# A change to a kernel

A Trainium2 kernel in Tile for eight cores. Each change is traced through the code before it is run; then its result is given, and at the end why.

## The inputs

From the reference program:

~~~python
D_MODEL = 1024
BATCH = 1
SEQ = 512
DEPTH = 1
DEC_BATCH = 1
DEC_SEQ = 512
PAST_LEN = 128
N_HEADS = 8
QK_NOPE_DIM = 128
QK_ROPE_DIM = 64
QK_HEAD_DIM = QK_NOPE_DIM + QK_ROPE_DIM
V_HEAD_DIM = 128
Q_LORA_RANK = 384
KV_LORA_RANK = 256
ATTN_WIDTH = N_HEADS * V_HEAD_DIM
CONV_WIDTH = D_MODEL
CONV_KERNEL = 31
CONV_PAD = (CONV_KERNEL - 1) // 2
ROPE_THETA = 10000.0
Q_BLOCK = 128
EPS = 1e-6
SPLIT_SIZES = (Q_LORA_RANK, KV_LORA_RANK, QK_ROPE_DIM, ATTN_WIDTH, 2 * CONV_WIDTH, CONV_WIDTH, D_MODEL, D_MODEL)
D_IN = Q_LORA_RANK + KV_LORA_RANK + QK_ROPE_DIM + ATTN_WIDTH + 2 * CONV_WIDTH + CONV_WIDTH + D_MODEL + D_MODEL
kernel_name = "hybrid_mla_conformer_gated_encoder"
_drawn_inputs = setup_float32
def setup_float32(seed: int = 0) -> dict:
    key = jax.random.key(0)
    ks = jax.random.split(key, 20)
    f32 = jnp.float32
    def w(k, shape, fan_in):
        return jax.random.normal(k, shape, f32) * (fan_in ** -0.5)
    def gain(k, shape):
        return 1.0 + 0.02 * jax.random.normal(k, shape, f32)
    return {
        "x_prompt": jax.random.normal(ks[0], (BATCH, SEQ, D_MODEL), f32),
        "x_sample": jax.random.normal(ks[1], (DEC_BATCH, DEC_SEQ, D_MODEL), f32),
        "norm_g": gain(ks[2], (DEPTH, D_MODEL)),
        "w_in": w(ks[3], (DEPTH, D_MODEL, D_IN), D_MODEL),
        "q_lora_g": gain(ks[4], (DEPTH, Q_LORA_RANK)),
        "w_uq": w(ks[5], (DEPTH, Q_LORA_RANK, N_HEADS * QK_HEAD_DIM), Q_LORA_RANK),
        "kv_lora_g": gain(ks[6], (DEPTH, KV_LORA_RANK)),
        "w_ukv": w(ks[7], (DEPTH, KV_LORA_RANK, N_HEADS * (QK_NOPE_DIM + V_HEAD_DIM)), KV_LORA_RANK),
        "q_head_g": gain(ks[8], (DEPTH, QK_HEAD_DIM)),
        "k_head_g": gain(ks[9], (DEPTH, QK_HEAD_DIM)),
        "w_o_attn": w(ks[10], (DEPTH, ATTN_WIDTH, D_MODEL), ATTN_WIDTH),
        "dw_kernel": w(ks[11], (DEPTH, CONV_KERNEL, CONV_WIDTH), CONV_KERNEL),
        "dw_bias": 0.02 * jax.random.normal(ks[12], (DEPTH, CONV_WIDTH), f32),
        "conv_ln_g": gain(ks[13], (DEPTH, CONV_WIDTH)),
        "conv_ln_b": 0.02 * jax.random.normal(ks[14], (DEPTH, CONV_WIDTH), f32),
        "w_pw2": w(ks[15], (DEPTH, CONV_WIDTH, D_MODEL), CONV_WIDTH),
        "w_out": w(ks[16], (DEPTH, D_MODEL, D_MODEL), D_MODEL),
    }
def setup_float32(seed=0):
    import zlib
    import numpy as np
    out = dict(_drawn_inputs(seed))
    spreads = {}
    factors = {'norm_g': 8.0,
     'q_lora_g': 8.0,
     'kv_lora_g': 8.0,
     'q_head_g': 8.0,
     'k_head_g': 8.0,
     'dw_bias': 25.884,
     'conv_ln_g': 37.222,
     'conv_ln_b': 38.838}
    for name, (base, spread) in spreads.items():
        noise = np.random.default_rng([zlib.crc32(name.encode()), seed]).standard_normal(out[name].shape)
        drawn = base * np.exp(spread * noise) if base else spread * noise
        out[name] = __import__('jax').numpy.asarray(drawn.astype(out[name].dtype))
    for name, factor in factors.items():
        out[name] = (out[name] * factor).astype(out[name].dtype)
    return out
def setup_inputs():
    return {k: jnp.asarray(v).astype(jnp.bfloat16) for k, v in setup_float32(0).items()}
~~~

## The kernel

This version passes the check below.

~~~python
import contextlib
import math
import numpy as np
import ml_dtypes
import concourse.bass as bass
from concourse.libnrt import PhysicalAddress, get_dma_mask_from_physical, physical_to_logical_core_id
from concourse import mybir
BF = mybir.dt.bfloat16
F32 = mybir.dt.float32
F16 = mybir.dt.float16
I32 = mybir.dt.int32
AF = mybir.ActivationFunctionType
OP = mybir.AluOpType
AX = mybir.AxisListType
ABH = ("core_a", "core_b", "hbm")
GROUPS = [list(range(8))]
EPS = 1e-6
def input_shard_spec():
    return {
        "x_prompt": (None, ABH, None),
        "x_sample": (None, ABH, None),
        "w_uq": (None, None, ABH),
        "w_ukv": (None, None, ABH),
        "dw_kernel": (None, None, ABH),
        "dw_bias": (None, ABH),
    }
def _consts():
    b = ml_dtypes.bfloat16
    mask = np.zeros((128, 32), np.float32)
    for p in range(128):
        mask[p, p % 32] = 0.5
    sel = np.zeros((32, 4, 8), np.float32)
    for s in range(4):
        for i in range(8):
            sel[4 * i + s, s, i] = 1.0
    selp = np.zeros((128, 32), np.float32)
    selp[:32] = sel.reshape(32, 32)
    cb = np.concatenate([mask, selp], axis=1).astype(b)
    half = 32
    inv = 1.0 / (10000.0 ** (np.arange(half, dtype=np.float32) / np.float32(half)))
    ang = np.arange(512, dtype=np.float32)[None, :] * inv.astype(np.float32)[:, None]
    c, s = np.cos(ang).astype(np.float32), np.sin(ang).astype(np.float32)
    ct = np.concatenate([c, c, -s, s], axis=0).astype(np.float16)
    return cb, ct
def kernel(tc, ins, outs):
    nc = tc.nc
    cb_np, ct_np = _consts()
    cb_d = nc.inline_tensor(cb_np, name="cb_const")
    ct_d = nc.inline_tensor(ct_np, name="ct_const")
    w_in = ins["w_in"]
    E = mybir.EngineType
    with tc.sbuf_pool(name="sb", bufs=1) as sb, tc.psum_pool(name="ps", bufs=8) as psp, tc.sbuf_pool(name="tf", bufs=4) as tf, tc.sbuf_pool(name="ab", bufs=3) as ab:
        with contextlib.ExitStack() as order:
            order.enter_context(tc.manual_schedule(engines={E.PE, E.SP, E.DVE, E.Activation}))
            _body(tc, nc, ins, outs, w_in, cb_d, ct_d, sb, psp, tf, ab)
def _body(tc, nc, ins, outs, w_in, cb_d, ct_d, sb, psp, tf, ab):
    def T(name, shape, dt=BF, tag=None):
        return sb.tile(shape, dt, name=name, tag=tag or name)
    def F(name, shape):
        return tf.tile(shape, F32, name=name, tag="f")
    def PS(name):
        return psp.tile([128, 512], F32, name=name, tag="b")
    mm = nc.tensor.matmul
    sp, act, dve, pool = nc.sync, nc.scalar, nc.vector, nc.gpsimd
    wz = T("wz", [128, 512], tag="junk")
    dve.memset(wz[:], 0.0)
    wps = PS("wps")
    for _ in range(6):
        mm(wps[:], lhsT=wz[:, 0:128], rhs=wz[:], start=True, stop=True)
    xs = [T(f"xs{s}", [128, 512]) for s in range(2)]
    for s in range(2):
        sp.dma_start(out=xs[s][:], in_=ins[("x_prompt", "x_sample")[s]][0].rearrange("t (h d) -> (t h) d", h=2))
    pair = T("pair", [128, 64, 2])
    dve.memset(pair[:], 0.0)
    fold = T("fold", [128, 2, 64])
    dve.memset(fold[:], 0.0)
    identt = T("identt", [128, 128])
    dve.memset(identt[:], 0.0)
    for b in range(2):
        pool.affine_select(
            out=pair[:].rearrange("p a b -> p b a"), in_=pair[:].rearrange("p a b -> p b a"), compare_op=OP.not_equal, fill=1.0 / 1024,
            base=-b, pattern=[[0, 2], [-2, 64]], channel_multiplier=1)
    pool.affine_select(out=fold[:], in_=fold[:], compare_op=OP.not_equal, fill=1.0, base=0, pattern=[[-1, 2], [-2, 64]], channel_multiplier=1)
    pool.affine_select(out=identt[:], in_=identt[:], compare_op=OP.not_equal, fill=1.0, base=0, pattern=[[-1, 128]], channel_multiplier=1)
    ident = identt[:]
    gn = T("gn", [8, 128])
    cb = T("cb", [128, 64])
    mask = cb[:, 0:32]
    sel = cb[0:32, 32:64]
    wlat = [T(f"wlat{h}", [128, 4, 768], tag=f"R{h}") for h in range(2)]
    def rows(b, cols):
        return w_in[0, :, cols].rearrange("(j b p) e -> b p j e", j=2, b=4)[b]
    def load_lat(b, lo, hi, at):
        sp.dma_start(out=wlat[b // 2][:, 2 * (b % 2) : 2 * (b % 2) + 2, at : at + hi - lo], in_=rows(b, slice(lo, hi)))
    load_lat(0, 384, 704, 384)
    sp.dma_start(out=gn[:], in_=ins["norm_g"][0].rearrange("(c p) -> c p", p=128))
    for b in range(1, 4):
        load_lat(b, 384, 704, 384)
    for b in range(2):
        load_lat(b, 0, 384, 0)
    dwk = T("dwk", [32, 128])
    dve.memset(dwk[:], 0.0)
    gl = T("gl", [2, 128])
    glq = T("glq", [128, 3])
    gr = T("gr", [2, 128])
    gh = T("gh", [3, 128])
    gln = T("gln", [16, 128])
    pid = nc.sync.partition_id()
    def load_cols(t, col, n):
        sp.dma_start(out=t[:], in_=w_in[0, :, bass.ds(col, n)].rearrange("(c p) e -> p c e", p=128))
    wcab = T("wcab", [128, 8, 2, 128])
    def load_glu(b, gs=(1, 0)):
        for g in gs:
            sp.dma_start(out=wcab[:, 2 * b : 2 * b + 2, g, :], in_=rows(b, bass.ds(pid * 128 + 1728 + 1024 * g, 128)))
    load_glu(0, (1,))
    sp.dma_start(out=cb[:], in_=cb_d[:, :])
    eps1 = T("eps1", [128, 1], F32)
    dve.memset(eps1[:], EPS)
    warm = T("warm", [128, 1], F32)
    act.activation(warm[:], eps1[:], AF.Sqrt)
    ones = T("ones", [128, 128])
    dve.memset(ones[:], 1.0)
    halfm = T("halfm", [128, 128])
    dve.memset(halfm[:], 0.5)
    eps192 = T("eps192", [128, 1], F32)
    dve.memset(eps192[:], 192.0 * EPS)
    junk = T("junk2", [128, 2, 512], tag="sqkn")
    ssa = [T(f"ssa{s}", [128, 1]) for s in range(2)]
    ssd = [T(f"ssd{s}", [128, 1]) for s in range(2)]
    stdx = T("stdx", [128, 2], F32)
    rx = T("rx", [128, 2], F32)
    dx = [T(f"dx{s}", [128, 128]) for s in range(2)]
    gps = PS("gps")
    order = nc.allow_low_precision(reason="quarter-row sums of squares go to the PE")
    order.__enter__()
    for s in range(2):
        act.activation(junk[:, s, 0:256], xs[s][:, 0:256], AF.Square, accum_out=ssa[s][:])
        dve.scalar_tensor_tensor(out=junk[:, s, 256:512], in0=xs[s][:, 256:512], scalar=1.0, in1=xs[s][:, 256:512], op0=OP.mult, op1=OP.mult, accum_out=ssd[s][:])
    dve.tensor_copy(gl[:, 0:1], fold[0:2, 0, 0:1])
    dve.tensor_copy(glq[:, 0:1], fold[:, 0, 0:1])
    dve.tensor_copy(gr[:, 0:1], fold[0:2, 0, 0:1])
    pool.dma_start(out=glq[:], in_=ins["q_lora_g"][0].rearrange("(p c) -> p c", p=128))
    pool.dma_start(out=gl[:], in_=ins["kv_lora_g"][0].rearrange("(c p) -> c p", p=128))
    pool.dma_start(out=dwk[0:31, :], in_=ins["dw_kernel"][0])
    for i, g in enumerate(("q_head_g", "k_head_g")):
        pool.dma_start(out=gr[i : i + 1, 0:64], in_=ins[g][0][128:192].unsqueeze(0))
    order.__exit__(None, None, None)
    for s in range(2):
        for k, t in enumerate((ssa, ssd)):
            mm(gps[:, 8 + s : 9 + s], lhsT=pair[:].rearrange("p a b -> p (a b)"), rhs=t[s][:], start=k == 0, stop=k == 1)
    Gn = T("Gn", [128, 8], F32)
    mm(gps[:, 0:8], lhsT=gn[:], rhs=ident[0:8, 0:8], start=True, stop=True)
    for _ in range(2):
        mm(wps[:], lhsT=wz[:, 0:128], rhs=wz[:], start=True, stop=True)
    act.activation(stdx[:], gps[:, 8:10], AF.Sqrt, bias=eps1[:])
    dve.reciprocal(rx[:], stdx[:])
    for s in range(2):
        dve.tensor_scalar(dx[s][:], fold[:].rearrange("p h t -> p (h t)"), rx[:, s : s + 1], None, op0=OP.mult)
    dve.tensor_copy(Gn[:], gps[:, 0:8])
    for h in range(2):
        act.copy(wlat[h][:, :, 704:736], wlat[h][:, :, 672:704])
        act.copy(wlat[h][:, :, 736:768], wlat[h][:, :, 640:672])
    hown = [T(f"hown{b}", [128, 2, 128]) for b in range(4)]
    hall = [T(f"hall{b}", [128, 2, 8, 128]) for b in range(4)]
    tps = [PS(f"tp{b}") for b in range(4)]
    for s in range(2):
        for b in range(4):
            mm(tps[b][:, s * 128 : s * 128 + 128], lhsT=xs[s][:, b * 128 : b * 128 + 128], rhs=dx[s][:], start=True, stop=True)
    for b in range(4):
        n = 1 if b == 0 else 2
        for h in range(0, 2, n):
            dve.tensor_tensor(
                out=hown[b][:, h : h + n, :].rearrange("p h (s t) -> p h s t", s=2),
                in0=tps[b][:, 0:256].rearrange("p (s h t) -> p h s t", s=2, h=2)[:, h : h + n],
                in1=Gn[:].rearrange("p (h b) -> p b h", h=2)[:, b, h : h + n].unsqueeze(2).unsqueeze(3).to_broadcast([128, n, 2, 64]), op=OP.mult)
        if b == 0:
            dve.tensor_copy(wcab[0:1, 0, 0, 0:1], hown[0][0:1, 0, 0:1])
    load_glu(0, (0,))
    load_glu(1)
    upad = T("upad", [128, 2, 544])
    dve.memset(upad[:], 0.0)
    wga = T("wga", [128, 8, 128])
    wukv = T("wukv", [128, 2, 256])
    wuq3 = T("wuq3", [128, 3, 192])
    wuqr = T("wuqr", [128, 3, 128])
    ct = T("ct", [128, 512], F16)
    wgc = T("wgc", [128, 8, 128])
    wmg = [T(f"wmg{k}", [128, 8, 128]) for k in range(2)]
    lk, stL, lq = PS("lk"), PS("stL"), PS("lq")
    sqL = T("sqL", [128, 5, 128])
    stdL = T("stdL", [128, 2, 128], F32)
    rL = T("rL", [128, 2, 128], F32)
    lat = [T("latk", [128, 3, 128]), T("latq", [128, 3, 128])]
    la = [T("lak", [128, 8, 3, 128], tag="R2"), T("laq", [128, 8, 3, 128], tag="R3")]
    def latmm(pt, base, cs):
        for c in cs:
            for b in range(3):
                mm(pt[:, b * 128 : b * 128 + 128],
                   lhsT=wlat[c // 4][:, c % 4, slice(b, 384, 3) if pt is lq else slice(base + b * 128, base + b * 128 + 128)],
                   rhs=hown[c // 2][:, c % 2, :], start=c == 0 and b == 0, stop=c == 7 and b == 2)
    for c in (0, 2):
        latmm(lk, 384, (c, c + 1))
        latmm(lq, 0, (c, c + 1))
    act.copy(hown[1][0:1, 0, 0:1], hown[1][0:1, 0, 0:1])
    def hallsend(bs):
        with tc.collective(replica_groups=GROUPS, shared_outs=[hall[b][:] for b in bs], sems=2, stream=f"h{bs[0]}") as cc:
            incs = [cc.remote_dma_broadcast_einops(hall[b][:], hown[b][:], remote_sem=cc.sems[k], repeat="R p c t -> S p c R t") for k, b in enumerate(bs)]
            for k, b in enumerate(bs):
                cc.wait_inc(cc.sems[k], incs[k], acquire=[hall[b][:]])
    hallsend((0, 1))
    dve.tensor_copy(wlat[1][0:1, 0, 0:1], hown[1][0:1, 0, 0:1])
    for b in range(2, 4):
        load_lat(b, 0, 384, 0)
    load_glu(2, (1,))
    for i, g in enumerate(("q_head_g", "k_head_g")):
        sp.dma_start(out=gh[i : i + 1, :], in_=ins[g][0][0:128].unsqueeze(0))
    sp.dma_start(out=gh[2:3, :], in_=ins["dw_bias"][0].rearrange("(c p) -> c p", p=128))
    load_glu(2, (0,))
    sp.dma_start(out=gln[0:8, :], in_=ins["conv_ln_g"][0].rearrange("(c p) -> c p", p=128))
    sp.dma_start(out=gln[8:16, :], in_=ins["conv_ln_b"][0].rearrange("(c p) -> c p", p=128))
    latmm(lk, 384, range(4, 8))
    act.activation(sqL[:, 3:5, :], lk[:, 0:256], AF.Square)
    act.copy(lat[0][:, 2, :], lk[:, 256:384])
    GL = T("GL", [128, 5], F32)
    pa = [PS(f"pa{h}") for h in range(2)]
    pb = [PS(f"pb{h}") for h in range(2)]
    def convmm(b, ws=(0, 1)):
        for i in ws:
            pp = (pb, pa)[i]
            for c in (2 * b, 2 * b + 1):
                for h in range(2):
                    mm(pp[h][:], lhsT=wcab[:, c, 1 - i, :], rhs=hall[b][:, c % 2, 4 * h : 4 * h + 4, :], start=c == 0, stop=c == 7)
    convmm(0, (0,))
    for b in range(2):
        mm(stL[:, 128:256], lhsT=ones[:], rhs=sqL[:, 3 + b, :], start=b == 0, stop=b == 1)
    convmm(0, (1,))
    act.activation(stdL[:, 1, :], stL[:, 128:256], AF.Sqrt, scale=1.0 / 256, bias=eps1[:])
    act.copy(hown[2][0:1, 0, 0:1], hown[2][0:1, 0, 0:1])
    dve.reciprocal(rL[:, 1, :], stdL[:, 1, :])
    dve.tensor_copy(wcab[0:1, 6, 1, 0:1], rL[0:1, 1, 0:1])
    load_glu(3)
    dve.tensor_copy(gr[:, 64:96], gr[:, 32:64])
    dve.tensor_copy(gr[:, 96:128], gr[:, 0:32])
    convmm(1)
    kps = PS("kps")
    mm(kps[:, 34:36], lhsT=gl[:], rhs=ident[0:2, 0:2], start=True, stop=True)
    mm(kps[:, 32:34], lhsT=gr[:], rhs=ident[0:2, 0:2], start=True, stop=True)
    mm(kps[:, 64:67], lhsT=gh[:], rhs=ident[0:3, 0:3], start=True, stop=True)
    mm(kps[:, 96:128], lhsT=dwk[:], rhs=ident[0:32, 0:32], start=True, stop=True)
    for s in range(4):
        for j in range(4):
            mm(kps[32 * s : 32 * s + 32, j * 8 : j * 8 + 8], lhsT=dwk[:, 32 * j : 32 * j + 32], rhs=sel[:, s * 8 : s * 8 + 8],
               start=True, stop=True, tile_position=(0, 32 * s))
    kcol = T("kcol", [128, 32])
    dve.tensor_copy(kcol[:], kps[:, 0:32])
    dve.tensor_copy(hown[3][0:1, 0, 0:1], hown[3][0:1, 0, 0:1])
    dve.tensor_copy(wga[0:1, 0, 0:1], hown[3][0:1, 0, 0:1])
    load_cols(wga, pid * 128 + 704, 128)
    sp.dma_start(out=wukv[:], in_=ins["w_ukv"][0].rearrange("(c p) e -> p c e", p=128))
    dve.tensor_copy(GL[:, 3:5], kps[:, 34:36])
    dve.tensor_copy(GL[:, 0:3], glq[:])
    for b in range(2):
        dve.scalar_tensor_tensor(
            out=lat[0][:, b, :], in0=lk[:, b * 128 : b * 128 + 128], scalar=GL[:, 3 + b : 4 + b],
            in1=rL[:, 1, :], op0=OP.mult, op1=OP.mult)
    hallsend((2, 3))
    taps = T("taps", [128, 3], F32)
    dve.tensor_scalar(taps[:], kps[:, 124:127], 0.5, None, op0=OP.mult)
    GR = T("GR", [128, 2], F32)
    dve.tensor_copy(GR[:], kps[:, 32:34])
    GH = T("GH", [128, 19], F32)
    dve.tensor_copy(GH[:, 0:3], kps[:, 64:67])
    gqk = T("gqk", [128, 1], F32)
    dve.tensor_mul(gqk[:], GH[:, 0:1], GH[:, 1:2])
    bias_c = GH[:, 2:3]
    Wt = T("Wt", [128, 32, 32])
    dve.tensor_tensor(
        out=Wt[:], in0=kcol[:].unsqueeze(2).to_broadcast([128, 32, 32]),
        in1=mask.unsqueeze(1).to_broadcast([128, 32, 32]), op=OP.mult)
    dve.tensor_copy(lat[0][0:1, 0, 0:1], lat[0][0:1, 0, 0:1])
    latmm(lq, 0, range(4, 8))
    act.activation(sqL[:, 0:3, :], lq[:, 0:384], AF.Square)
    convmm(2, (0,))
    for b in range(3):
        mm(stL[:, 0:128], lhsT=ones[:], rhs=sqL[:, b, :], start=b == 0, stop=b == 2)
    mm(kps[:, 67:83], lhsT=gln[:], rhs=ident[0:16, 0:16], start=True, stop=True)
    act.activation(stdL[:, 0, :], stL[:, 0:128], AF.Sqrt, scale=1.0 / 384, bias=eps1[:])
    dve.tensor_copy(wuq3[0:1, 0, 0:1], stdL[0:1, 0, 0:1])
    sp.dma_start(out=wuq3[:], in_=ins["w_uq"][0].rearrange("(p c) e -> p c e", p=128))
    dve.tensor_copy(ct[0:1, 0:1], stdL[0:1, 0, 0:1])
    sp.dma_start(out=ct[:], in_=ct_d[:, :])
    dve.reciprocal(rL[:, 0, :], stdL[:, 0, :])
    for b in range(3):
        dve.scalar_tensor_tensor(
            out=lat[1][:, b, :], in0=lq[:, b * 128 : b * 128 + 128], scalar=GL[:, b : b + 1],
            in1=rL[:, 0, :], op0=OP.mult, op1=OP.mult)
    dve.tensor_scalar(GH[:, 3:19], kps[:, 67:83], 0.25, None, op0=OP.mult)
    f2 = lambda ap: ap.rearrange("p b t -> p (b t)")
    with tc.collective(replica_groups=GROUPS, shared_outs=[t[:] for t in la], sems=2, stream="lat") as cc:
        incs = [cc.remote_dma_broadcast_einops(
            la[i][:].rearrange("p r b t -> p r (b t)"), f2(lat[i][:]), remote_sem=cc.sems[i], repeat="R p f -> S p R f") for i in range(2)]
        for i in range(2):
            cc.wait_inc(cc.sems[i], incs[i], acquire=[la[i][:]])
    convmm(2, (1,))
    convmm(3)
    tb = F("tb", [128, 2, 512])
    for h in range(2):
        act.activation(tb[:, h, :], pb[h][:], AF.Tanh, scale=0.5)
    v4 = lambda ap, s: ap.rearrange("p (r s t) -> p r s t", r=4, s=2)[:, :, s, :]
    for s in range(2):
        for h in range(2):
            dve.scalar_tensor_tensor(
                out=upad[:, s, 15 + 256 * h : 15 + 256 * h + 256].rearrange("p (r t) -> p r t", r=4),
                in0=v4(tb[:, h, :], s), scalar=1.0, in1=v4(pa[h][:], s), op0=OP.add, op1=OP.mult)
    U = T("U", [128, 4, 2, 540])
    for j in range(4):
        dve.tensor_copy(U[0:32, j, :, :], upad[32 * j : 32 * j + 32, :, 0:540])
    ckv = T("ckv", [128, 2, 2, 512])
    pool.tensor_copy(ckv[:, 0, :, :].rearrange("p b (r t) -> p b r t", r=8), la[0][:, :, 0:2, 0:64].rearrange("p r b t -> p b r t"))
    for j in range(4):
        for s in range(1, 4):
            eng = (sp, pool)[(3 * j + s) % 2]
            eng.dma_start(out=U[32 * s : 32 * s + 32, j, :, :], in_=upad[32 * j : 32 * j + 32, :, s : s + 540])
    prod = [T(f"prod{s}", [128, 3, 512], F32, tag=f"R{s}") for s in range(2)]
    acc = T("acc", [128, 2, 512], F32, tag="t1")
    def tap(s, k):
        act.activation(prod[s][:, k, :], upad[:, s, 28 + k : 540 + k], AF.Copy, scale=taps[:, k : k + 1])
    def tapsum(s):
        pool.tensor_add(acc[:, s, :], prod[s][:, 0, :], prod[s][:, 1, :])
        pool.tensor_add(acc[:, s, :], acc[:, s, :], prod[s][:, 2, :])
    Tq = T("Tq", [128, 512], F32)
    Tk = T("Tk", [128, 512], F32)
    ga = T("ga", [128, 1024])
    pg = [PS(f"pg{h}") for h in range(2)]
    def gamm(h, cs=range(8)):
        for c in cs:
            mm(pg[h][:], lhsT=wga[:, c // 2 + 4 * (c % 2), :], rhs=hall[c // 2][:, c % 2, 4 * h : 4 * h + 4, :], start=c == 0, stop=c == 7)
    tga = F("tga", [128, 2, 512])
    def gatn(h):
        act.activation(tga[:, h, :], pg[h][:], AF.Tanh, scale=0.5)
    def gael(h):
        dve.scalar_tensor_tensor(out=ga[:, h * 512 : h * 512 + 512], in0=tga[:, h, :], scalar=1.0, in1=pg[h][:], op0=OP.add, op1=OP.mult)
    gamm(0)
    gcs = T("gcs", [128, 8, 128])
    gc = T("gc", [128, 8, 128])
    mgs = T("mgs", [128, 8, 2, 128], F16)
    mg = T("mg", [128, 8, 2, 128], F16)
    gp = {}
    def gmm(w, key, h, cs):
        if (key, h) not in gp:
            gp[(key, h)] = PS(f"pm{key}_{h}")
        for c in cs:
            mm(gp[(key, h)][:], lhsT=w[:, c // 2 + 4 * (c % 2), :], rhs=hall[c // 2][:, c % 2, 4 * h : 4 * h + 4, :], start=c == 0, stop=c == 7)
    def gcunit(h):
        gmm(wgc, "c", h, range(8))
        pp = gp[("c", h)]
        t = ab.tile([128, 512], F32, name="gt", tag="gt")
        act.activation(t[:], pp[:], AF.Tanh, scale=0.5)
        if h:
            att_s(2)
            ln1()
            ln2(0)
            ln2(1)
            return t, pp
        gcel(h, t, pp)
    def gcel(h, t, pp):
        dve.scalar_tensor_tensor(out=f2(gcs[:, 4 * h : 4 * h + 4, :]), in0=t[:], scalar=1.0, in1=pp[:], op0=OP.add, op1=OP.mult)
    def mghalf(n):
        k, h, q = n // 4, n // 2 % 2, n % 2
        gmm(wmg[k], f"m{k}", h, range(4 * q, 4 * q + 4))
    def mga(n):
        k, h = n // 2, n % 2
        act.activation(mgs[:, 4 * h : 4 * h + 4, k, :], gp[(f"m{k}", h)][:].rearrange("p (r t) -> p r t", r=4), AF.Tanh, scale=0.5)
    def gcsend():
        with tc.collective(replica_groups=GROUPS, shared_outs=[gc[:]], sems=1, stream="gc") as cc:
            n = cc.remote_dma_broadcast_einops(gc[:], gcs[:], remote_sem=cc.sems[0], rearrange="R p S f -> S p R f")
            cc.wait_inc(cc.sems[0], n, acquire=[gc[:]])
    def mgsend():
        with tc.collective(replica_groups=GROUPS, shared_outs=[mg[:]], sems=1, stream="mg") as cc:
            n = cc.remote_dma_broadcast_einops(
                mg[:].rearrange("p r b t -> p r (b t)"), mgs[:].rearrange("p r b t -> p r (b t)"),
                remote_sem=cc.sems[0], rearrange="R p S f -> S p R f")
            cc.wait_inc(cc.sems[0], n, acquire=[mg[:]])
    cvs = T("cvs", [128, 8, 2, 64])
    cvr = T("cvr", [128, 8, 128])
    cvp = {}
    def dwconv(s, ts=range(7)):
        if s not in cvp:
            cvp[s] = PS(f"cv{s}")
        cv = cvp[s]
        for i in ts:
            for j in range(4):
                mm(cv[32 * j : 32 * j + 32, :], lhsT=Wt[:, j * 8 + i, :], rhs=U[:, j, s, 4 * i : 4 * i + 512],
                   start=i == 0, stop=i == 6, tile_position=(0, 32 * j))
        if 6 not in ts:
            return
        dve.scalar_tensor_tensor(
            out=cvs[:, :, s, :], in0=cv[:].rearrange("p (r t) -> p r t", r=8), scalar=bias_c,
            in1=acc[:, s, :].rearrange("p (r t) -> p r t", r=8), op0=OP.add, op1=OP.add)
    def cvsend():
        with tc.collective(replica_groups=GROUPS, shared_outs=[cvr[:]], sems=1, stream="cv") as cc:
            n = cc.remote_dma_broadcast_einops(
                cvr[:], cvs[:].rearrange("p r s t -> p r (s t)"), remote_sem=cc.sems[0], rearrange="R p S f -> S p R f")
            cc.wait_inc(cc.sems[0], n, acquire=[cvr[:]])
    kn = T("kn", [128, 2, 512])
    kr = T("kr", [128, 2, 512])
    qn = T("qn", [128, 2, 512])
    qr = T("qr", [128, 2, 512])
    V = T("V", [128, 2, 4, 128])
    kA = T("kA", [128, 2, 512])
    kAs = T("kAs", [128, 2, 512])
    rks = T("rks", [128, 8], F32)
    rkd = nc.dram_tensor("rk_scratch", [1024], F32, kind="Internal")
    sqkr = T("sqkr", [128, 2, 512])
    sqkn = T("sqkn", [128, 2, 512])
    sqq = T("sqq", [128, 2, 512])
    sqr = T("sqr", [128, 2, 512])
    rk = F("rk", [128, 2, 512])
    v3 = lambda ap: ap.rearrange("p (r t) -> p r t", r=8)
    lkv = lambda b, s: la[0][:, :, b, s * 64 : s * 64 + 64]
    lqv = lambda b, s: la[1][:, :, b, s * 64 : s * 64 + 64]
    for s in range(2):
        act.activation(v3(sqkr[:, s, :]), lkv(2, s), AF.Square)
    gatn(0)
    gael(0)
    pk = {}
    qs = PS("qs")
    for s in range(2):
        pk[s] = PS(f"pk{s}")
        for c in range(2):
            mm(v3(pk[s][:]), lhsT=wukv[:, c, 0:128], rhs=lkv(c, s), start=c == 0, stop=c == 1)
        act.activation(sqkn[:, s, :], pk[s][:], AF.Square)
    tap(0, 0)
    tap(0, 1)
    tap(0, 2)
    tap(1, 0)
    tapsum(0)
    dve.tensor_copy(wuqr[:, :, 0:64], wuq3[:, :, 128:192])
    dve.tensor_copy(wuqr[:, :, 64:96], wuq3[:, :, 160:192])
    dve.tensor_copy(wuqr[:, :, 96:128], wuq3[:, :, 128:160])
    dve.tensor_scalar(Tk[:], ct[:], GR[:, 1:2], None, op0=OP.mult)
    dve.tensor_scalar(Tq[:], ct[:], GR[:, 0:1], None, op0=OP.mult)
    gamm(1, range(4))
    def qmm(s):
        pq = PS(f"pq{s}")
        for c in range(3):
            mm(v3(pq[:]), lhsT=wuq3[:, c, 0:128], rhs=lqv(c, s), start=c == 0, stop=c == 2)
        act.activation(sqq[:, s, :], pq[:], AF.Square)
        act.activation(qn[:, s, :], pq[:], AF.Copy, scale=gqk[:])
        pqr = PS(f"pqr{s}")
        for c in range(3):
            mm(v3(pqr[:]), lhsT=wuqr[:, c, :], rhs=lqv(c, s), start=c == 0, stop=c == 2)
        act.activation(sqr[:, s, :], pqr[:], AF.Square)
        dve.tensor_tensor(out=qr[:, s, :], in0=pqr[:], in1=Tq[:], op=OP.mult)
    def stats(base, sa, sbb):
        for s in range(2):
            for b in range(4):
                col = base + s * 4 + b
                mm(qs[:, col : col + 1], lhsT=sa[:, s, b * 128 : b * 128 + 128], rhs=ones[:, 0:1], start=True, stop=False)
                mm(qs[:, col : col + 1], lhsT=sbb[:, s, b * 128 : b * 128 + 128], rhs=halfm[:, 0:1], start=False, stop=True)
    ss8 = T("ss8", [128, 16], F32)
    rst8 = T("rst8", [128, 16], F32)
    u8 = T("u8", [128, 16], F32)
    sclq = rst8[:, 0:8]
    def newton8(o):
        v, r, u = ss8[:, o : o + 8], rst8[:, o : o + 8], u8[:, o : o + 8]
        dve.tensor_scalar(v, qs[:, o : o + 8], 192.0 * EPS, None, op0=OP.add)
        dve.tensor_scalar(r.bitcast(I32), v.bitcast(I32), -0.5, 1597463007.0, op0=OP.mult, op1=OP.add)
        for _ in range(2):
            dve.scalar_tensor_tensor(out=u, in0=r, scalar=-0.5, in1=v, op0=OP.mult, op1=OP.mult)
            dve.tensor_mul(u, u, r)
            dve.scalar_tensor_tensor(out=r, in0=u, scalar=1.5, in1=r, op0=OP.add, op1=OP.mult)
    R192 = math.sqrt(192.0)
    stats(8, sqkn, sqkr)
    gamm(1, range(4, 8))
    gatn(1)
    newton8(8)
    dve.tensor_scalar(rks[:], rst8[:, 8:16], R192, None, op0=OP.mult)
    sp.dma_start(out=rkd[:].rearrange("(b t) -> t b", t=128), in_=rks[:])
    def kAmul(s):
        dve.tensor_tensor(out=v3(kA[:, s, :]), in0=lkv(2, s), in1=v3(Tk[:]), op=OP.mult)
        for h in range(2):
            sp.dma_start(out=kAs[64 * h : 64 * h + 64, s, :], in_=kA[64 * (1 - h) : 64 * (1 - h) + 64, s, :])
    kAmul(0)
    kAmul(1)
    for s in range(2):
        sp.dma_start(out=rk[:, s, :], in_=rkd[512 * s : 512 * s + 512].unsqueeze(0).to_broadcast([128, 512]))
    load_cols(wgc, pid * 128 + 3776, 128)
    for k in range(2):
        load_cols(wmg[k], pid * 128 + 4800 + 1024 * k, 128)
    qmm(0)
    gael(1)
    qmm(1)
    tap(1, 1)
    tap(1, 2)
    tapsum(1)
    pool.tensor_copy(ckv[:, 1, :, :].rearrange("p b (r t) -> p b r t", r=8), la[0][:, :, 0:2, 64:128].rearrange("p r b t -> p b r t"))
    def ksum(s):
        dve.tensor_add(kA[:, s, :], kA[:, s, :], kAs[:, s, :])
    def kfin(s):
        dve.tensor_tensor(out=kn[:, s, :], in0=pk[s][:], in1=rk[:, s, :], op=OP.mult)
        dve.tensor_tensor(out=kr[:, s, :], in0=kA[:, s, :], in1=rk[:, s, :], op=OP.mult)
    def vmm(s):
        pv = PS(f"pv{s}")
        for kc in range(4):
            for c in range(2):
                mm(pv[:, kc * 128 : kc * 128 + 128], lhsT=ckv[:, s, c, kc * 128 : kc * 128 + 128],
                   rhs=wukv[:, c, 128:256], start=c == 0, stop=c == 1)
        act.copy(V[:, s, :, :], pv[:])
    ats = [T(f"ats{s}", [128, 8, 64]) for s in range(2)]
    PTt, Pt, St, dgt, smt, nbt = {}, {}, {}, {}, {}, {}
    def att_s(i):
        s, b = divmod(i, 4)
        St[i] = S = PS(f"S{i}")
        mm(S[:], lhsT=qn[:, s, b * 128 : b * 128 + 128], rhs=kn[:, s, :], start=True, stop=False)
        mm(S[:], lhsT=qr[:, s, b * 128 : b * 128 + 128], rhs=kr[:, s, :], start=False, stop=True)
        mx = ab.tile([128, 1], F32, name="mx", tag="mx")
        dve.reduce_max(mx[:], S[:], axis=AX.X)
        nb = ab.tile([128, 1], F32, name="nb", tag="nb")
        dve.tensor_scalar(nb[:], mx[:], sclq[:, i : i + 1], -1.0, op0=OP.mult, op1=OP.mult)
        nbt[i] = nb
    def att_e(i):
        S, nb = St[i], nbt[i]
        P = ab.tile([128, 512], BF, name="P", tag="P")
        sm = ab.tile([128, 1], F32, name="sm", tag="sm")
        act.activation(P[:], S[:], AF.Exp, bias=nb[:], scale=sclq[:, i : i + 1], accum_out=sm[:])
        Pt[i], smt[i] = P, sm
    def att_d(i):
        rs = ab.tile([128, 1], F32, name="rs", tag="rs")
        dve.reciprocal(rs[:], smt[i][:])
        dg = ab.tile([128, 128], BF, name="dg", tag="dg")
        dve.tensor_scalar(dg[:], ident, rs[:], 0.5, op0=OP.mult, op1=OP.mult)
        dgt[i] = dg
    def att_t(i, eng):
        s, b = divmod(i, 4)
        if b == 0:
            PTt[s] = T(f"PT{s}", [128, 4, 512], tag=("ckv", "U")[s])
        pt = PS(f"pt{i}")
        for kc in range(4):
            mm(pt[:, kc * 128 : kc * 128 + 128], lhsT=Pt[i][:, kc * 128 : kc * 128 + 128], rhs=dgt[i][:], start=True, stop=True)
        o, ii = PTt[s][:, :, b * 128 : b * 128 + 128], pt[:].rearrange("p (k q) -> p k q", k=4)
        if eng is act:
            act.copy(o, ii)
        else:
            dve.tensor_copy(o, ii)
    def att_v(s):
        po = PS(f"po{s}")
        for kc in range(4):
            mm(po[:], lhsT=V[:, s, kc, :], rhs=PTt[s][:, kc, :], start=kc == 0, stop=kc == 3)
        return po
    def att_o(s, po):
        dve.tensor_tensor(
            out=ats[s][:], in0=po[:].rearrange("p (r t) -> p r t", r=8),
            in1=ga[:].rearrange("p (r s t) -> p r s t", r=8, s=2)[:, :, s, :], op=OP.mult)
    ksum(0)
    dwconv(0)
    kfin(0)
    dwconv(1)
    cvsend()
    stats(0, sqq, sqr)
    newton8(0)
    vmm(0)
    att_s(0)
    att_e(0)
    wpw = T("wpw", [128, 8, 1024])
    wo = T("wo", [128, 8, 1024])
    wout = [T(f"wout{b}", [128, 2, 1024], tag=f"R{b}") for b in range(4)]
    def late(t, name, flag):
        for h in range(2):
            dve.tensor_copy(t[0:1, 4 * h, 0:1], flag)
        for h in range(2):
            sp.dma_start(out=t[:, 4 * h : 4 * h + 4, :], in_=ins[name][0, h * 512 : h * 512 + 512, :].rearrange("(c p) e -> p c e", p=128))
    late(wpw, "w_pw2", cvs[0:1, 0, 1, 0:1])
    xc = T("xc", [128, 8, 128], tag="sqkn")
    z = T("z", [128, 8, 128], tag="sqq")
    zw = T("zw", [128, 1024], tag="sqr")
    cvo = T("cvo", [128, 8, 128], tag="sqkr")
    mex = T("mex", [128, 256])
    sqc = T("sqc", [128, 8, 128], tag="junk")
    lns = T("lns", [128, 6], F32)
    lhl = T("lhl", [128, 2])
    zt = F("zt", [128, 8, 128])
    st = {}
    def ln0():
        act.activation(sqc[:], cvr[:], AF.Square)
    def ln1():
        st["pln"] = pln = PS("pln")
        for k, t in enumerate((cvr, sqc)):
            for r in range(8):
                mm(pln[:, k : k + 1], lhsT=t[:, r, :], rhs=ones[:, 0:1], start=r == 0, stop=r == 7)
    def ln2(part):
        pln = st["pln"]
        mean, nv, y, u = [lns[:, k : k + 1] for k in range(4)]
        if part == 0:
            dve.tensor_scalar(mean, pln[:, 0:1], 1.0 / 1024, None, op0=OP.mult)
            dve.scalar_tensor_tensor(out=nv, in0=mean, scalar=0.5, in1=mean, op0=OP.mult, op1=OP.mult)
            dve.scalar_tensor_tensor(out=nv, in0=pln[:, 1:2], scalar=-0.5 / 1024, in1=nv, op0=OP.mult, op1=OP.add)
        elif part == 1:
            dve.tensor_copy(lhl[:, 0:1], mean)
            dve.tensor_scalar(nv, nv, 0.0, -0.5 * EPS, op0=OP.min, op1=OP.add)
            dve.tensor_scalar(y.bitcast(I32), nv.bitcast(I32), -0.5, 519526879.0, op0=OP.mult, op1=OP.add)
        else:
            o = lhl[:, 1:2] if part == 3 else y
            dve.scalar_tensor_tensor(out=u, in0=y, scalar=y, in1=nv, op0=OP.mult, op1=OP.mult)
            dve.scalar_tensor_tensor(out=o, in0=u, scalar=1.5, in1=y, op0=OP.add, op1=OP.mult)
    def ln3():
        plb = PS("plb")
        for k in range(2):
            mm(plb[:, k * 128 : k * 128 + 128], lhsT=lhl[:, k : k + 1].to_broadcast([128, 128]), rhs=ident, start=True, stop=True)
        dve.tensor_copy(mex[:], plb[:, 0:256])
    def ln4(k):
        dve.tensor_tensor(out=xc[:], in0=(cvr, xc)[k][:], in1=mex[:, k * 128 : k * 128 + 128].unsqueeze(1).to_broadcast([128, 8, 128]), op=(OP.subtract, OP.mult)[k])
    def ln5(rs):
        for r in rs:
            (pool if r >= 5 else dve).tensor_scalar(z[:, r, :], xc[:, r, :], GH[:, 3 + r : 4 + r], GH[:, 11 + r : 12 + r], op0=OP.mult, op1=OP.add)
    def ln5b(h):
        act.activation(zt[:, 4 * h : 4 * h + 4, :], z[:, 4 * h : 4 * h + 4, :], AF.Tanh, scale=2.0)
    def ln6():
        dve.scalar_tensor_tensor(out=zw[:], in0=f2(zt[:]), scalar=1.0, in1=f2(z[:]), op0=OP.add, op1=OP.mult)
    def ln7():
        dve.tensor_tensor(out=f2(cvo[:]), in0=zw[:], in1=f2(gc[:]), op=OP.mult)
    t1 = T("t1", [128, 8, 128], F32)
    atr = [T(f"atr{s}", [128, 8, 64]) for s in range(2)]
    merged = [T(f"merged{s}", [128, 8, 64]) for s in range(2)]
    xres = [T(f"xres{s}", [128, 512]) for s in range(2)]
    yct = {}
    def yc(hb, ms=range(4)):
        if hb not in yct:
            yct[hb] = PS(f"yc{hb}")
        yp = yct[hb]
        for m in ms:
            mb = hb * 4 + m
            for c in range(8):
                mm(yp[:, m * 128 : m * 128 + 128], lhsT=wpw[:, c, mb * 128 : mb * 128 + 128], rhs=cvo[:, c, :], start=c == 0, stop=c == 7)
        if 3 not in ms:
            return
        dve.scalar_tensor_tensor(
            out=t1[:, 4 * hb : 4 * hb + 4, :], in0=mg[:, 4 * hb : 4 * hb + 4, 1, :], scalar=1.0,
            in1=yp[:].rearrange("p (m t) -> p m t", m=4), op0=OP.add, op1=OP.mult)
    def atsend(s):
        with tc.collective(replica_groups=GROUPS, shared_outs=[atr[s][:]], sems=1, stream=f"at{s}") as cc:
            n = cc.remote_dma_broadcast_einops(
                atr[s][:], ats[s][:], remote_sem=cc.sems[0], rearrange="R p S f -> S p R f")
            cc.wait_inc(cc.sems[0], n, acquire=[atr[s][:]])
    def ya(s, hbs=range(2)):
        for hb in hbs:
            t2 = F("t2", [128, 4, 64])
            n = 2 if s else 4
            for m in range(0, 4, n):
                yp = PS(f"ya{s}{hb}{m}")
                for i in range(n):
                    mb = hb * 4 + m + i
                    for c in range(8):
                        mm(yp[:, i * 64 : i * 64 + 64], lhsT=wo[:, c, mb * 128 : mb * 128 + 128], rhs=atr[s][:, c, :], start=c == 0, stop=c == 7)
                dve.scalar_tensor_tensor(
                    out=t2[:, m : m + n, :], in0=mg[:, 4 * hb + m : 4 * hb + m + n, 0, s * 64 : s * 64 + 64], scalar=1.0,
                    in1=yp[:, 0 : n * 64].rearrange("p (m t) -> p m t", m=n), op0=OP.add, op1=OP.mult)
                dve.tensor_add(merged[s][:, 4 * hb + m : 4 * hb + m + n, :], t1[:, 4 * hb + m : 4 * hb + m + n, s * 64 : s * 64 + 64], t2[:, m : m + n, :])
    fin = [[T(f"fin{s}{n}", [128, 256]) for n in range(2)] for s in range(2)]
    fall = [[T(f"fall{s}{n}", [128, 8, 256], tag=f"hall{2 * s + n}") for n in range(2)] for s in range(2)]
    fps = {}
    def outmm(s, n, q):
        if (s, n) not in fps:
            fps[(s, n)] = PS(f"fp{s}{n}")
        fp = fps[(s, n)]
        for c in range(4 * q, 4 * q + 4):
            for h in range(2):
                mm(fp[64 * h : 64 * h + 64, 0:256], lhsT=merged[s][:, c, :], rhs=wout[c // 2][:, c % 2, h * 512 + n * 256 : h * 512 + n * 256 + 256],
                   start=c == 0, stop=c == 7, tile_position=(0, 64 * h))
        if q:
            dve.scalar_tensor_tensor(out=fin[s][n][:], in0=fp[:, 0:256], scalar=0.5, in1=xres[s][:, n * 256 : n * 256 + 256], op0=OP.mult, op1=OP.add)
    def outsend():
        pieces = [(s, n) for s in range(2) for n in range(2)]
        flat = [fall[s][n][:] for s, n in pieces]
        with tc.collective(replica_groups=GROUPS, shared_outs=flat, sems=4, stream="out") as cc:
            for arm in tc.SwitchCoreId([mybir.EngineType.Pool, mybir.EngineType.SP, mybir.EngineType.Activation], n=256):
                phys = int(arm) % 128
                me = arm.logical % 8
                chip = {physical_to_logical_core_id(p, arm.node_id_4): p for p in range(phys - phys % 8, phys - phys % 8 + 8)}
                root = chip[arm.logical - me]
                dst = PhysicalAddress.from_phys(root, node_id=arm.node_id_4)
                if me:
                    for k, (s, n) in enumerate(pieces):
                        cc.remote_dma(
                            fall[s][n][:, me, :], fin[s][n][:], remote_sem=cc.sems[k], pid=dst.pnc, routing_id=dst.rid,
                            dma_engine_mask=get_dma_mask_from_physical(phys, root))
                else:
                    cc.wait_entry_barrier(synchronizes=flat)
                    total = sum(get_dma_mask_from_physical(p, root).bit_count() for p in chip.values() if p != root)
                    for k, (s, n) in enumerate(pieces):
                        cc.wait_inc(cc.sems[k], total, acquire=[fall[s][n][:]])
                    for s, n in pieces:
                        rows = outs[s][0].rearrange("(r t) d -> t r d", t=64)
                        for h in range(2):
                            cols = slice(h * 512 + n * 256, h * 512 + n * 256 + 256)
                            pool.dma_start(out=rows[:, 0, cols], in_=fin[s][n][h * 64 : h * 64 + 64, :])
                            (act if s and h else sp).dma_start(out=rows[:, 1:8, cols], in_=fall[s][n][h * 64 : h * 64 + 64, 1:8, :])
    att_s(1)
    att_e(1)
    att_d(0)
    att_d(1)
    gcunit(0)
    ln0()
    ksum(1)
    kfin(1)
    vmm(1)
    def step(i, hook=None):
        if i + 1 < 8:
            att_d(i + 1)
        if i + 2 < 8:
            att_s(i + 2)
        if hook:
            hook()
        att_t(i, act)
        if i + 2 < 8:
            att_e(i + 2)
    gc1 = gcunit(1)
    att_t(0, act)
    att_e(2)
    def loadwout(b, flag):
        dve.tensor_copy(wout[b][0:1, 0, 0:1], flag)
        sp.dma_start(out=wout[b][:], in_=ins["w_out"][0, b * 256 : b * 256 + 256, :].rearrange("(c p) e -> p c e", p=128))
    mghalf(0)
    def h1():
        ln2(2)
        gcel(1, *gc1)
        ln2(3)
    step(1, h1)
    gcsend()
    late(wo, "w_o_attn", gcs[0:1, 7, 0:1])
    mghalf(1)
    step(2)
    mga(0)
    mghalf(2)
    ln3()
    ln4(0)
    step(3, lambda: ln4(1))
    ln5(range(0, 8))
    loadwout(0, mgs[0:1, 0, 0, 0:1])
    loadwout(1, mgs[0:1, 0, 0, 0:1])
    mghalf(3)
    mga(1)
    mghalf(4)
    ln5b(0)
    ln5b(1)
    def h4():
        po0 = att_v(0)
        ln6()
        ln7()
        att_o(0, po0)
    step(4, h4)
    atsend(0)
    mghalf(5)
    mga(2)
    att_d(6)
    att_s(7)
    att_t(5, act)
    att_e(7)
    mghalf(6)
    mghalf(7)
    mga(3)
    yc(0, (0, 1))
    step(6)
    mgsend()
    loadwout(2, mgs[0:1, 7, 1, 0:1])
    loadwout(3, mgs[0:1, 7, 1, 0:1])
    for s in range(2):
        dve.tensor_copy(xres[s][0:1, 0:1], mgs[0:1, 7, 1, 0:1])
        for h in range(2):
            sp.dma_start(out=xres[s][64 * h : 64 * h + 64, :], in_=ins[("x_prompt", "x_sample")[s]][0, :, h * 512 : h * 512 + 512])
    yc(0, (2, 3))
    yc(1)
    step(7)
    ya(0, (0,))
    att_o(1, att_v(1))
    atsend(1)
    ya(0, (1,))
    outmm(0, 0, 0)
    outmm(0, 1, 0)
    outmm(0, 0, 1)
    outmm(0, 1, 1)
    ya(1)
    outmm(1, 0, 0)
    outmm(1, 0, 1)
    outmm(1, 1, 0)
    outmm(1, 1, 1)
    outsend()
~~~

## The check

Each version is built for the chip and then run in the instruction-level simulator with its race detector on. The run must end, and the outputs must be finite and agree with the reference within bounds. A version can fail by a data race, a semaphore race, a deadlock, NaN or inf, wrong values, a read of memory that it has not written, or a refusal by the build. The simulator fills memory that was never written with NaN and refuses most reads of bytes that still belong to an earlier tile. Tile gives a tile its slot at its first write; tiles of one tag take their slots in the order in which the code first writes them, while other ready work may be reordered; a deadlock over slots is found when the kernel is built. The race detector takes semaphore waits and drains, with what follows from them, as order. Queue order serves between TensorE's matmuls and transposes, except in the row-tile case below; on another engine it does not order a compute instruction's write after an earlier compute instruction's read, whatever the distance. It also counts as data races, when nothing orders them, two engines on one PSUM bank and 32-partition quadrant, reads included; two matmuls from different row tiles of one tiling mode into one bank and quadrant; and two Pool instructions in which different Q7 cores both read or both write the same 16 partitions, the cores being counted from each operand's start partition. A wait on an engine's compute instruction covers its earlier compute instructions. Most reads of SBUF or PSUM bytes last written under another tensor's name are refused, padding included.

## Change 1, to the kernel above

~~~diff
--- before.py
+++ after.py
@@ -245,7 +245,6 @@
     kps = PS("kps")
     mm(kps[:, 34:36], lhsT=gl[:], rhs=ident[0:2, 0:2], start=True, stop=True)
     mm(kps[:, 32:34], lhsT=gr[:], rhs=ident[0:2, 0:2], start=True, stop=True)
-    mm(kps[:, 64:67], lhsT=gh[:], rhs=ident[0:3, 0:3], start=True, stop=True)
     mm(kps[:, 96:128], lhsT=dwk[:], rhs=ident[0:32, 0:32], start=True, stop=True)
     for s in range(4):
         for j in range(4):
@@ -279,6 +278,7 @@
         in1=mask.unsqueeze(1).to_broadcast([128, 32, 32]), op=OP.mult)
     dve.tensor_copy(lat[0][0:1, 0, 0:1], lat[0][0:1, 0, 0:1])
     latmm(lq, 0, range(4, 8))
+    mm(kps[:, 64:67], lhsT=gh[:], rhs=ident[0:3, 0:3], start=True, stop=True)
     act.activation(sqL[:, 0:3, :], lq[:, 0:384], AF.Square)
     convmm(2, (0,))
     for b in range(3):
@@ -732,9 +732,7 @@
     step(2)
     mga(0)
     mghalf(2)
-    ln3()
-    ln4(0)
-    step(3, lambda: ln4(1))
+    step(3, lambda: (ln3(), ln4(0), ln4(1)))
     ln5(range(0, 8))
     loadwout(0, mgs[0:1, 0, 0, 0:1])
     loadwout(1, mgs[0:1, 0, 0, 0:1])
~~~

### Trace

1. The diff, hunk by hunk.
 - Hunk 1 removes `mm(kps[:, 64:67], lhsT=gh[:], ...)` from the group of small matmuls into the PSUM tile `kps` (tag "b", one 2 KiB bank).
 - Hunk 2 puts the same matmul after `latmm(lq, 0, range(4, 8))` and before the Square of `lq`.
 - Hunk 3 moves `ln3()` and `ln4(0)` from before `step(3, ...)` into its hook. This touches `plb` (tag "b"), `mex`, `xc`, and the PE, DVE and PSUM slot order.

2. Hunk 1, readers of `kps[:, 64:67]`. After the removal the writers of `kps` at that place cover columns 34:36, 32:34, 96:128 and, through the loop, 0:32. For s=0, j=0 the output is partitions 0:32, columns 0:8; for s=1, j=2 it is partitions 32:64, columns 16:24; for s=3, j=3 it is partitions 96:128, columns 24:32. None reaches 64:67.

3. Question: does any reader of 64:67 stand between the old place and the new one? Lines following the old place: `kcol` reads 0:32, `GL[:, 3:5]` reads 34:36, `taps` reads 124:127, `GR` reads 32:34, then `dve.tensor_copy(GH[:, 0:3], kps[:, 64:67])`. Next come `gqk` from `GH[:, 0:1]` and `GH[:, 1:2]`, `bias_c = GH[:, 2:3]`, `Wt`, the touch of `lat[0]`, `latmm(lq, 0, range(4, 8))`, and only then the moved matmul. The reader is thus traced before the writer.

4. Could scheduling put the matmul ahead of the copy anyway? Dependencies come from the order in which the code makes the accesses. The copy comes first, so the pair is a write after a read: the matmul waits for the copy, never the reverse. PE and DVE are also listed in `manual_schedule`. No later line writes `GH[:, 0:3]` again (`GH[:, 3:19]` is the only other write). So the copy takes whatever the bank holds at columns 64:67.

5. What does the bank hold? Tag "b" has 8 slots. By first write: `wps`, `gps`, `tp0` to `tp3` take six, then `lk` and `lq` take the last two. Next come `pb0`, `pb1`, `stL`, `pa0`, `pa1`, `kps`, the fourteenth tile, in slots released by the first six. A `tp` bank had columns 0:256 written, and `wps` had all 512; there columns 64:67 were last written under another tensor's name. If the slot were that of `gps`, only columns 0:10 were written by it and 64:67 have no earlier write among these tiles. In every case `kps` itself has not written them.

6. Do the other matmuls' `start=True` flags supply the data? The Trainium skill's page "PSUM — Partial Sum Buffer" says `first_mm` clears written-bits over the bank and quadrants, not data, and bytes outside the output keep old contents. The columns therefore stay stale; the copy is a read of bytes that `kps` does not own by a write.

7. The moved matmul's own operands: `gh` is filled by three DMAs before `convmm(0, (0,))`, rows 0, 1 and 2, all 128 columns; `ident[0:3, 0:3]` is ready. It lands in the same open-ended bank as finished groups, so clearing bits hurts no later accumulation: the one later matmul there, columns 67:83, is a single start-and-stop. That operand side holds, but the result has no reader left.

8. Hunk 3: `step(3, hook)` runs `att_d(4)`, `att_s(5)`, the hook, `att_t(3, act)`, `att_e(5)`. New first-write order is `S5`, `plb`, `pt3`, against `plb`, `S5`, `pt3` before. `lhl[:, 1:2]` was written by `ln2(3)` in step 1, and `lhl[:, 0:1]` by `ln2(1)`. `mex` is then copied before `ln4(0)` reads it, `ln4(0)` precedes `ln4(1)`, and `ln5` follows the step.

9. Slots in that window: live tiles include `S4`, `S5`, the `m0` second half, `plb` and `pt3`, five of eight. `plb` is released by a DVE copy queued after the `S5` maximum, which needs only the PE's `S5` matmuls already issued. No cycle appears, and the tuple lambda calls all three functions in order.

10. Weighing: the hunk 3 reorder closes. The `GH[:, 0:3]` copy is certain on every schedule and occurs early, at the first read of columns 64:67 in `kps`. The forecast is a refused read of memory not written under this tile's name; NaN through `gqk` and `bias_c` is the second possibility only if such a read were let through.

Verdict before the run: it reads memory that it has not written, or goes out of bounds (chance of passing: 2 in 100).

### Result

The version read memory that it had not written, or went out of bounds.

~~~text
concourse.bass_interp.WorkerFailure: Worker process crashed during simulation: 1 (exit code 1), 2 (exit code 1), 3 (exit code 1), 4 (exit code 1), 5 (exit code 1), 6 (exit code 1), 7 (exit code 1), 8 (exit code 1)
Worker 1 raised RuntimeError: Attempt to read data for psum tensor kps_347 (id: 14) accessed memory that's potentially conflicting with
- tp3_222 (line 62, id: 6)
(The other workers' errors are in this exception's `raised`, and on stderr.)
~~~

## Trying a fix

Step 3 found it, and step 5 named the candidates: the refused tensor is `kps_347` (id 14), and its older owner `tp3_222` (line 62, id 6) is one of the `tp` banks. The readers of `kps[:, 64:67]` must follow the moved matmul, which keeps its new place.

~~~diff
--- before.py
+++ after.py
@@ -269,7 +269,5 @@
     dve.tensor_copy(GR[:], kps[:, 32:34])
     GH = T("GH", [128, 19], F32)
-    dve.tensor_copy(GH[:, 0:3], kps[:, 64:67])
     gqk = T("gqk", [128, 1], F32)
-    dve.tensor_mul(gqk[:], GH[:, 0:1], GH[:, 1:2])
     bias_c = GH[:, 2:3]
     Wt = T("Wt", [128, 32, 32])
@@ -280,4 +278,6 @@
     latmm(lq, 0, range(4, 8))
     mm(kps[:, 64:67], lhsT=gh[:], rhs=ident[0:3, 0:3], start=True, stop=True)
+    dve.tensor_copy(GH[:, 0:3], kps[:, 64:67])
+    dve.tensor_mul(gqk[:], GH[:, 0:1], GH[:, 1:2])
     act.activation(sqL[:, 0:3, :], lq[:, 0:384], AF.Square)
     convmm(2, (0,))
~~~

The copy now follows its matmul, and `gqk` follows the copy; both precede `qmm` and `dwconv`, which use them. `kps` already lives until the read of columns 67:83, so no slot lasts longer. The new risk is a PE and DVE wait cycle, but the copy needs only the earlier matmul and the later one waits for it. In the third hunk `S5`, `plb` and `pt3` find released slots. A second fault hidden there remains possible but unlikely. Chance of passing: 91 in 100.

The patched version passed the check.

The run confirms the cure: `GH[:, 0:3]` now reads the transposed `gh`, and the whole program passes, though the patched version was not run on a chip. The moved matmul and the third hunk both stay. Given up is the early place of the copy and `gqk` before `Wt`; they now sit behind `latmm(lq, 0, range(4, 8))`. The third hunk was tested only together with the rest. No other place needs mending.

## Why change 1 failed

Outside a run-time loop, a read that Tile orders sees only writes traced before it; that rule comes from the order of the code, while the refusal is the check's. Before the change the `gh` matmul stood above the copy and protected it. A chip would be harmed too, though this was not run: by the Trainium skill's PSUM page a `first_mm` clears bits, not data, so stale products would enter `gqk` and `bias_c`.

The trace in hindsight. The forecast was right, by the right cause. Step 3 decided it, with step 2's count of columns. Step 5 left open which old tile lay in the bank; the message settles it. Step 9 is incomplete: "the PE's `S5` matmuls already issued" holds for the `S5` maximum, but `plb`'s release by `dve.tensor_copy(mex[:], plb[:, 0:256])` also needs the two matmuls of `ln3`. Its "five of eight" counts `S4`, whose last read, in `att_e(4)`, stands in `step(2)`, so in the order of the code no more than the other four are in use there; the patched version, which has the same `step(3, ...)` line, shows that no deadlock arises. Step 10's second possibility, NaN, does not fit the bank that `kps` took: columns 64:67 had been written there, so a read let through would have given wrong values instead.

To carry over. When a write is moved later, such as a matmul into part of a shared PSUM tile, find every read that overlaps its bytes and is meant to see its data, and check that each still comes after it in the code; `start=True` on neighbouring columns supplies no data.
